# A change to a kernel

A Trainium2 kernel in raw Bass. Each change is traced through the code before it is run; then its result is given, and at the end why.

## The inputs

From the reference program:

~~~python
D_MODEL = 2048
BATCH = 1
SEQ = 256
DEPTH = 1
ATT_HEADS = 16
ATT_KV_HEADS = 2
HEAD_DIM = 64
ATT_WIDTH = ATT_HEADS * HEAD_DIM
KV_WIDTH = ATT_KV_HEADS * HEAD_DIM
GROUP = ATT_HEADS // ATT_KV_HEADS
WINDOW = 128
BLOCK = 128
ROT_DIM = HEAD_DIM // 4
ROPE_THETA = 500000.0
HG_HEADS = 8
HG_EXPAND = 128
HG_HEAD_V = 128
HG_F_WIDTH = HG_HEADS * HG_EXPAND
HG_V_WIDTH = HG_HEADS * HG_HEAD_V
CHUNK = 64
N_LB = DEPTH + 1
FFN_HIDDEN = ((8 * D_MODEL // 3 + 255) // 256) * 256
N_MOD = 6
IN_COLS = ATT_WIDTH + 2 * KV_WIDTH + 2 * HG_F_WIDTH + 2 * HG_V_WIDTH + 2 * D_MODEL
EPS = 1e-6
PLE_DIM = 256
ATT_HEAD_DIM = 64
ATT_WIDTH_2 = D_MODEL // 2
ATT_HEADS_2 = ATT_WIDTH_2 // ATT_HEAD_DIM
BAND_CHUNKS = 9
MAX_REL_DIST = 256
GLA_HEADS = 4
GLA_WIDTH = D_MODEL // 2
GLA_DV = GLA_WIDTH // GLA_HEADS
GLA_KEY_WIDTH = GLA_WIDTH // 2
GLA_DK = GLA_KEY_WIDTH // GLA_HEADS
GLA_GATE_RANK = 16
GLA_GATE_TAU = 16.0
MIX_WIDTH = ATT_WIDTH_2 + GLA_WIDTH
D_FF = 5632
CONV_WIDTH = 3
def setup_inputs(seed=0):
    out = dict(first_inputs(seed))
    for name, value in second_inputs(seed + 1).items():
        if name != "x":
            out[name + "_2"] = value
    return out
def setup_inputs(seed=0):
    import zlib
    import numpy as np
    out = dict(_drawn_inputs(seed))
    spreads = {}
    factors = {'attn_sinks': 2.68,
     'hg_lower_bounds': 3.502,
     'gla_norm_w_2': 3.563,
     'b_ffn_conv_2': 4.668,
     'norm_ple_w_2': 27.221,
     'att_rel_bias_2': 3.854}
    for name, (base, spread) in spreads.items():
        noise = np.random.default_rng([zlib.crc32(name.encode()), seed]).standard_normal(out[name].shape)
        drawn = base * np.exp(spread * noise) if base else spread * noise
        out[name] = __import__('jax').numpy.asarray(drawn.astype(out[name].dtype))
    for name, factor in factors.items():
        out[name] = (out[name] * factor).astype(out[name].dtype)
    return out
~~~

## The kernel

This version passes the check below. Parts that the changes do not touch are left out, as marked.

~~~python
from contextlib import ExitStack, contextmanager
import numpy as np
import concourse.bass as bass
from concourse import mybir
from concourse.alu_op_type import AluOpType as ALU
ACT = mybir.ActivationFunctionType
AX_X = mybir.AxisListType.X
F32 = mybir.dt.float32
F32R = mybir.dt.float32r
I32 = mybir.dt.int32
P = 128
TOK = 256
TT = TOK // P
D = 2048
KD = D // P
# ... lines 16 to 18 left out
ATT_H, KV_H, HD = 16, 2, 64
# ... lines 20 to 22 left out
CHUNK = 64
# ... lines 24 to 133 left out
        after = self.split_turn
# ... lines 135 to 167 left out
class Plan:
    def __init__(self):
        self.n, self.split, self.fill, self.q, self.mod_units = 0, 0, [0] * 4, [0, 0], 0
        full = (KD, COLS)
        half = (ATT_W // P, COLS)
        self.first = Phase(self, 1, [full, full, (KD, 2 * KV_W), full], quarters=True)
        self.mix_in = Phase(self, 1, [None] * 4 + [full] * 7
                            + [full, half] * (2 * D // COLS) + [full] * (D // COLS),
                            mod=[0] * 4 + [2, 2, 2, 1, 1, 2, 2] + [0] * 4 + [2, 1] * 3
                            + [3, 1] * 3 + [4, 4, 4, 3])
        self.up1, self.down1 = [], []
        for _, n in FFN_PARTS:
            self.up1.append(Phase(self, n, [full, full]))
            self.down1.append(Phase(self, 2, [(4 * n, COLS), (4 * n, COLS)], mod=[0, 4]))
        self.mix_in2 = Phase(self, 1, [full] * 8 + [None] + [full] * 4
                             + [half] * (D // COLS))
        self.mix_out2 = Phase(self, D // COLS // 2, [half, half], pair0=1)
        self.proj = [Phase(self, 1, [(2 * PLE // P, COLS // 2)] * 2, pair0=1, tight=True)]
        self.up2, self.down2 = [], []
        for _, n in FFN_PARTS:
            self.up2.append(Phase(self, n, [full, full]))
            self.down2.append(Phase(self, 2, [(4 * n, COLS), (4 * n, COLS)]))
        self.proj.append(Phase(self, 1, [(2 * PLE // P, COLS // 2)] * 2, tight=True))
        self.ple = Phase(self, 1, [full] * (D // COLS))
ALL_BANKS = (1, 1, 1, 1)
SIDE = {
    (5, 0): [("rope", ALL_BANKS)],
    (5, 1): [("rope4", (1, 0, 0, 0))],
    (5, 2): [("attn0_s0", ALL_BANKS)],
    (6, 0): [("mod_in0", (0, 0, 0, 1))],
    (6, 1): [("attn0_t0", ALL_BANKS)],
    (6, 2): [("attn0_s1", ALL_BANKS)],
    (7, 0): [("attn0_v0", (1, 0, 0, 0))],
    (7, 1): [("attn0_t1", ALL_BANKS)],
    (7, 2): [("attn0_s2", ALL_BANKS)],
    (8, 0): [("attn0_v1", (1, 0, 0, 0))],
    (8, 1): [("attn0_t2", ALL_BANKS)],
    (8, 2): [("attn0_s3", ALL_BANKS)],
    (9, 0): [("attn0_v2", (1, 0, 0, 0)), ("mod_in1", (0, 0, 0, 1))],
    (9, 1): [("attn0_t3", ALL_BANKS)],
    (10, 0): [("attn0_v3", (1, 0, 0, 0))],
    (10, 1): [("att0", ALL_BANKS)],
    (10, 2): [("diag0", ALL_BANKS)],
    (11, 0): [("level0", ALL_BANKS)],
    (11, 1): [("mod_in2", (0, 0, 0, 1))],
    (11, 2): [("level1", ALL_BANKS)],
    (12, 1): [("level2", ALL_BANKS)],
    (13, 1): [("level3", ALL_BANKS)],
    (13, 2): [("level4", ALL_BANKS)],
    (15, 0): [("level5", ALL_BANKS)],
    (16, 1): [("rec0_k", ALL_BANKS)],
    (17, 0): [("rec0_u0", (1, 1, 0, 0)), ("rec0_u1", (0, 0, 1, 1))],
    (17, 1): [("rec0_u2", (1, 1, 0, 0))],
    (17, 2): [("rec0_o", ALL_BANKS)],
    (19, 0): [("heads0", ALL_BANKS)],
    (19, 2): [("mod_in3", (0, 0, 0, 1))],
    (20, 1): [("mod_in4", (0, 0, 0, 1))],
    (21, 2): [("mod_in5", (0, 0, 0, 1))],
    (23, 2): [("mod_in6", (0, 0, 0, 1))],
    (25, 2): [("mod_in7", (0, 0, 0, 1))],
    (26, 0): [("merged_a", ALL_BANKS)],
    (26, 1): [("merged_b", (1, 1, 0, 0))],
    (27, 0): [("merged_c", (1, 1, 0, 0))],
    (27, 2): [("mod_in8", (0, 0, 0, 1))],
    (28, 1): [("mod_in9", (0, 0, 0, 1))],
    (29, 1): [("mod_in10", (0, 0, 0, 1))],
    (30, 1): [("mod_in11", (0, 0, 0, 1))],
}
LEVEL_EXP = {(10, 2): 0, (11, 0): 1, (11, 2): 2, (12, 1): 3, (13, 0): 4, (14, 0): 5}
LEVEL_FACTORS = {(10, 2): 0, (11, 1): 1, (12, 0): 2, (13, 0): 3, (13, 1): 4, (14, 1): 5}
LEVEL_GRAM = {(11, 0): 0, (11, 2): 1, (12, 1): 2, (13, 1): 3, (13, 2): 4, (15, 0): 5}
SCORES = {(5, 2): 0, (6, 2): 1, (7, 2): 2, (8, 2): 3}
TURN = {(6, 1): 0, (7, 1): 1, (8, 1): 2, (9, 1): 3}
VALUES = {(7, 0): 0, (8, 0): 1, (9, 0): 2, (10, 0): 3}
MOD_SUM = {(6, 0): 0, (9, 0): 1, (11, 1): 2, (19, 2): 3, (20, 1): 4, (21, 2): 5, (23, 2): 6, (25, 2): 7,
           (27, 2): 8, (28, 1): 9, (29, 1): 10, (30, 1): 11}
MERGED = [("merged_a", b) for b in range(4)] + [("merged_b", b) for b in range(2)] + [("merged_c", b) for b in range(2)]
SIDE_2 = {
    (2, 1): [("conv", ALL_BANKS)],
    (4, 0): [("low_rank", (0, 1, 0, 0))],
    (4, 2): [("attn1_s0", ALL_BANKS)],
    (5, 1): [("attn1_t0", ALL_BANKS)],
    (5, 2): [("attn1_s1", ALL_BANKS)],
    (6, 0): [("attn1_v0", (1, 0, 0, 0))],
    (6, 1): [("attn1_t1", ALL_BANKS)],
    (6, 2): [("attn1_s2", ALL_BANKS)],
    (7, 0): [("attn1_v1", (1, 0, 0, 0))],
    (7, 1): [("attn1_t2", ALL_BANKS)],
    (7, 2): [("attn1_s3", ALL_BANKS)],
    (9, 0): [("attn1_v2", (1, 0, 0, 0))],
    (9, 1): [("attn1_t3", ALL_BANKS)],
    (9, 2): [("gate", (1, 1, 0, 0))],
    (10, 0): [("attn1_v3", (1, 0, 0, 0))],
    (10, 1): [("att1", ALL_BANKS)],
    (11, 2): [("gla", (1, 1, 0, 0)), ("rec1_k", (0, 0, 1, 1))],
    (12, 1): [("ple", (1, 0, 0, 0))],
    (13, 0): [("rec1_u0", (1, 1, 0, 0)), ("rec1_u1", (0, 0, 1, 1))],
    (13, 1): [("rec1_u2", (1, 1, 0, 0))],
    (14, 0): [("rec1_o", ALL_BANKS)],
    (15, 1): [("heads1", ALL_BANKS)],
}
SCORES_2 = {(4, 2): 0, (5, 2): 1, (6, 2): 2, (7, 2): 3}
TURN_2 = {(5, 1): 0, (6, 1): 1, (7, 1): 2, (9, 1): 3}
VALUES_2 = {(6, 0): 0, (7, 0): 1, (9, 0): 2, (10, 0): 3}
def parts(phase, g):
    n = phase.end[g] - (phase.end[g - 1] if g else 0)
    return {8: [(0, 3), (3, 6), (6, 8)], 4: [(0, 2), (2, 4)], 0: []}[n]
def bank_uses(plan):
    uses = [("c", (1, 0, 0, 0)), ("norm0", (2, 2, 2, 2)), ("cols", (1, 0, 0, 0)), ("bias", (1, 0, 0, 0)),
            ("ada", (4, 0, 0, 0)), ("first_kv", (0, 1, 0, 0)), ("first_qh", (0, 0, 1, 1))]
    for at in sorted(SIDE):
        uses += SIDE[at]
    uses += [
        ("norm1", (2, 2, 2, 2)), ("up1_0", (FFN_PARTS[0][1],) * 4), ("mod_down0", (0, 0, 0, 2)),
        ("up1_1", (FFN_PARTS[1][1],) * 4), ("mod_down1", (0, 0, 0, 2)),
        ("norm2", (2, 2, 2, 2))]
    for at in sorted(SIDE_2):
        uses += SIDE_2[at]
    return uses + [
        ("norm3", (2, 2, 2, 2)), ("up2_0", (FFN_PARTS[0][1],) * 4),
        ("up2_1", (FFN_PARTS[1][1],) * 4),
        ("norm4", (2, 2, 2, 2))]
UNCOUNTED = ("first_kv", "first_qh", "up1_0", "up1_1", "up2_0", "up2_1")
def bank_bases(plan):
    at, full, base, full_base = [0] * 4, [0] * 4, {}, {}
    for name, uses in bank_uses(plan):
        base[name], full_base[name] = tuple(at), tuple(full)
# ... lines 295 to 299 left out
def turns(eng, n, first=0):
    if n == first + 1:
        yield first
    else:
        with eng.Fori(first, n) as i:
            yield i
def build_program(nc, a, out):
    plan = Plan()
    bank0, bank_full0 = bank_bases(plan)
    with ExitStack() as ctx:
# ... lines 310 to 312 left out
        def sem(name):
            if name not in sems:
                sems[name] = ctx.enter_context(nc.semaphore(name))
            return sems[name]
# ... lines 317 to 319 left out
        h_both = sb("h_both", [P, 2, KD, TOK], F32R)
        h_hi, h_lo = h_both[:, 0, :, :], h_both[:, 1, :, :]
# ... lines 322 to 438 left out
        pairs = ctx.enter_context(nc.psum_tensor("psum", [P, 4, COLS], F32))
        psum = [pairs[:, 2 * n:2 * n + 2, :] for n in range(2)]
        bank = ctx.enter_context(nc.psum_tensor("bank", [P, 4, COLS], F32))
# ... lines 442 to 449 left out
        bank_full = [sem(f"bank_full{n}") for n in range(4)]
# ... lines 451 to 466 left out
        def filled(name, b, k=0):
            return bank_full0[name][b] + k + 1
# ... lines 469 to 478 left out
        def mod_bias_uses(ph, i, n):
            first, per = [0, 0], [0, 0]
            for other, *_ in MODS:
# ... lines 482 to 487 left out
                first = [f + other.iters * x for f, x in zip(first, now)]
            b = mod_buffer(ph, n)
            before = sum(mod_buffer(ph, m) == b for m in range(n))
            return first[b] + i * per[b] + before + 1
        def load_mod(sp, ph, i, j, q):
# ... lines 493 to 495 left out
            if q % 4 == 0:
                s_ = ph.mod_sum(i, n) + 1 - ph.buffers
                if ph.iters > 1 or s_ > 0:
                    sp.wait_ge(sem("mod_summed"), s_)
                if ph.iters > 1:
                    sp.sem_inc(sem("slot_seen"), 1)
# ... lines 502 to 506 left out
            if ph.iters > 1:
                sp.sem_inc(sem("slot_seen"), 1)
            sp.dma_start(raw[:, j % 4], cut(w_ada, (q % 4) * KU, KU, g * COLS, COLS)
                         ).then_inc(raw_full[j % 4], 16)
        def add_mod(dve, ph, i, q, number, inc):
            n = q // 4
            place_ = mod_place(ph, n)
            j = number // 2
            acc = mod_acc[place_][:, mod_buffer(ph, n), :]
            done = 3 * (ph.mod_base + i * ph.mod_units + q)
            dve.wait_ge(raw_full[j % 4], 16 * (ph.fill0[j % 4] + i * ph.per[j % 4] + ph.occ[j] + 1))
            if q % 4 == 0:
                s_ = ph.mod_sum(i, n) + 1 - ph.buffers
                if ph.iters > 1 or s_ > 0:
                    dve.wait_ge(sem("mod_summed"), s_)
                dve.wait_ge(mod_b_full[mod_buffer(ph, n)], 16 * mod_bias_uses(ph, i, n))
            else:
                before = next(x[0] for x in ph.items if x[1:] == ("mod", q - 1))
                dve.wait_ge(split_lo, 8 + 2 * (ph.n0 + i * ph.turn) + before + 1)
            for k in range(KU):
                cc = cols[:, ROW["c"] + (q % 4) * KU + k:ROW["c"] + (q % 4) * KU + k + 1]
                if k:
                    dve.wait_ge(sem("mod_order"), done + k)
                start = mod_b[place_][:, mod_buffer(ph, n), :] if q % 4 == 0 and k == 0 else acc
                ins = nc.vector.scalar_tensor_tensor(acc, raw[:, j % 4, k, :], cc, start,
                                                     ALU.mult, ALU.add)
                if k < KU - 1:
                    ins.then_inc(sem("mod_order"), 1)
                else:
                    ins.then_inc(split_lo, inc)
        def sum_pe(pe, acc, o, as_rows):
            if as_rows:
                return pe.matmul(o, ones[:], acc, start=True, stop=True, skip_group_check=True)
            for f in range(4):
                part = slice(f * P, (f + 1) * P)
                mm = pe.matmul(o[:, f:f + 1], acc[:, part], ones[:, 0:1], start=(f == 0), stop=(f == 3),
                               skip_group_check=True)
            return mm
        def mod_bank(ph, i, n):
            name = mod_of(ph)
            if name == "mod_in":
                return f"mod_in{n}", 0
            return name, i * len(ph.sums) + n
        def mod_pe(pe, ph, i, g, only=None):
            for n, due in enumerate(ph.sums):
                if (due != g) if only is None else n != only:
                    continue
                place_ = mod_place(ph, n)
                b = mod_buffer(ph, n)
                stage, k = mod_bank(ph, i, n)
                pe.wait_ge(split_lo, ph.mod_done(i, n))
                pe.wait_ge(bank_free[3], fill(stage, 3, k))
                o = bank[:, 3, :]
                sum_pe(pe, mod_acc[place_][:, b, :], o, not 12 <= MOD_COLUMNS[mod_of(ph)][n] < 20
                       ).then_inc(bank_full[3], 1)
                pe.wait_ge(bank_full[3], filled(stage, 3, k))
                pe.sem_inc(sem("mod_summed"), 1)
        def mod_dve(dve, ph, i, g, only=None):
            for n, due in enumerate(ph.sums):
                if (due != g) if only is None else n != only:
                    continue
                stage, k = mod_bank(ph, i, n)
                dve.wait_ge(bank_full[3], filled(stage, 3, k))
                c = MOD_COLUMNS[mod_of(ph)][n]
                if 12 <= c < 20:
                    ins = nc.vector.tensor_copy(mod_cols[:, 4 * c:4 * c + 4], bank[:, 3, 0:4])
                else:
                    dst = gate_row[:, bass.ds((c % 4 + i) * COLS, COLS)]
                    ins = nc.vector.tensor_tensor(dst, dst, bank[:, 3, :], ALU.mult)
                ins.then_inc(bank_free[3], 1)
        def load_phase(sp, ph, source):
            with turns(sp, ph.iters) as i:
                for j, (g, k0, nk, ncol) in enumerate(ph.units):
                    if g == "mod":
                        load_mod(sp, ph, i, j, k0)
                        continue
                    sp.wait_ge(split_lo, 2 * ph.unit_number(i, j) + 2)
                    if ph.iters > 1:
                        sp.sem_inc(sem("slot_seen"), 1)
                    b = ph.buffer(j)
                    sp.dma_start(raw[:, b, 0:nk, 0:ncol], source(i, g, k0, nk, ncol)
                                 ).then_inc(raw_full[b], 16)
        def split_w_hi(act, ph, i, first, last):
            for idx in range(first, last):
                m, slot, inc, _, rs, h, full, ncol = ph.half(i, idx)
                act.wait_ge(raw_full[rs], full)
                act.wait_ge(w_used, m + 1)
                nc.scalar.activation(w_hi[:, slot, :, 0:ncol], raw[:, rs, 2 * h:2 * h + 2, 0:ncol],
                                     ACT.Copy).then_inc(split_hi, inc)
        def split_w_lo(dve, ph, i, first, last):
            for idx in range(first, last):
                m, slot, _, _, rs, h, full, ncol = ph.half(i, idx)
                for kind, turn, n, number, inc in ph.vector_items(i, idx):
                    if kind == "mod":
                        add_mod(dve, ph, turn, n, number, inc)
                        continue
                    dve.wait_ge(split_hi, m + 1)
                    nc.vector.tensor_tensor(w_lo[:, slot, :, 0:ncol],
                                            raw[:, rs, 2 * h:2 * h + 2, 0:ncol],
                                            w_hi[:, slot, :, 0:ncol].bitcast(F32),
                                            ALU.subtract).then_inc(split_lo, inc)
        def span(ph, g, final=False, part=None):
            first = (ph.end[g - 1] if g else 0) + 4
            last = ph.end[g] + 4
            if part is not None:
                first, last = first + part[0], first + part[1]
            if final:
                first, last = min(first, len(ph.halves)), min(last, len(ph.halves))
            return first, last
        def products(pe, ph, i, g, hi, lo, k_first=0, transposed=False, ready=None,
                     hidden=None, part=None):
            ps = psum[ph.pair[g]]
            start, stop = (ph.end[g - 1] if g else 0), ph.end[g]
            part = part or (0, stop - start)
            if part[0] == 0:
                pe.wait_ge(psum_free[ph.pair[g]], ph.free(i, g))
            for idx in range(start + part[0], start + part[1]):
                _, slot, inc, m, _, _, _, ncol = ph.half(i, idx)
                pe.wait_ge(split_lo, 8 + m + 1)
                if hidden and hidden[2] == 0 and idx % 2 == 0:
                    pe.wait_ge(hidden[0], hidden[1] + ph.halves[idx][3] // 4)
                if ready:
                    tile_ready(pe, ready, (k_first + ph.halves[idx][3]) // 2)
                for kk in range(2):
                    k = k_first + ph.halves[idx][3] + kk
                    first = idx == start and kk == 0
                    last = idx == stop - 1 and kk == 1
                    wh, wl = w_hi[:, slot, kk, :], w_lo[:, slot, kk, :]
                    if not transposed:
                        for t in range(TT):
                            o = ps[:, t, 0:ncol]
                            xh, xl = hi[:, k, t * P:(t + 1) * P], lo[:, k, t * P:(t + 1) * P]
                            pe.matmul(o, xh, wh[:, 0:ncol], start=first, stop=False,
                                      skip_group_check=True)
                            pe.matmul(o, xh, wl[:, 0:ncol], start=False, stop=False,
                                      skip_group_check=True)
                            mm = pe.matmul(o, xl, wh[:, 0:ncol], start=False, stop=last,
                                           skip_group_check=True)
                    else:
                        for f in range(-(-ncol // P)):
                            n = min(P, ncol - f * P)
                            o = ps[0:n, f // 2, (f % 2) * TOK:(f % 2 + 1) * TOK]
                            fh, fl = wh[:, f * P:f * P + n], wl[:, f * P:f * P + n]
                            pe.matmul(o, fh, hi[:, k, :], start=first and f % 2 == 0, stop=False,
                                      skip_group_check=True)
                            pe.matmul(o, fh, lo[:, k, :], start=False, stop=False,
                                      skip_group_check=True)
                            mm = pe.matmul(o, fl, hi[:, k, :], start=False, stop=last,
                                           skip_group_check=True)
                mm.then_inc(w_used, inc)
        x_t = tokbuf[:].rearrange("p t d -> p (t d)").rearrange("p (k t) -> p k t", t=TOK)
        def first_products(pe, q, g):
            ph = plan.first
            for h in range(2):
                idx = 2 * (len(ph.groups) * q + g) + h
                _, slot, inc, m, _, _, _, ncol = ph.half(0, idx)
                pe.wait_ge(sem("first_lo"), 2 * q + h + 1)
                pe.wait_ge(split_lo, 8 + m + 1)
                for kk in range(2):
                    k = ph.halves[idx][3] + kk
                    begin, end = k == 0, k == KD - 1
                    wh, wl = w_hi[:, slot, kk, :], w_lo[:, slot, kk, :]
                    if g < 3:
                        for t in range(TT):
                            o = psum[g][:, t, :] if g < 2 else bank[:, 1, t * ncol:(t + 1) * ncol]
                            xh, xl = h_hi[:, k, t * P:(t + 1) * P], h_lo[:, k, t * P:(t + 1) * P]
                            pe.matmul(o, xh, wh[:, 0:ncol], start=begin and (g < 2 or t == 0), stop=False,
                                      skip_group_check=True)
                            pe.matmul(o, xh, wl[:, 0:ncol], start=False, stop=False,
                                      skip_group_check=True)
                            mm = pe.matmul(o, xl, wh[:, 0:ncol], start=False, stop=end,
                                           skip_group_check=True)
                    else:
                        for f in range(4):
                            o = bank[:, 2 + f // 2, (f % 2) * TOK:(f % 2 + 1) * TOK]
                            fh, fl = wh[:, f * P:(f + 1) * P], wl[:, f * P:(f + 1) * P]
                            pe.matmul(o, fh, h_hi[:, k, :], start=begin and f % 2 == 0, stop=False,
                                      skip_group_check=True)
                            pe.matmul(o, fh, h_lo[:, k, :], start=False, stop=False,
                                      skip_group_check=True)
                            mm = pe.matmul(o, fl, h_hi[:, k, :], start=False, stop=end,
                                           skip_group_check=True)
                mm.then_inc(w_used, inc)
        def ada_sum_pe(pe, q):
            pe.wait_ge(sem("ada_used"), 4 + 8 * (q + 1))
            pe.wait_ge(bank_free[0], fill("ada", 0, q))
            for n in range(8):
                mm = pe.matmul(bank[:, 0, n:n + 1], ada_acc[:, q % 2, n // 4, (n % 4) * P:(n % 4 + 1) * P],
                               ones[:, 0:1], start=(n == 0), stop=(n == 7), skip_group_check=True)
            mm.then_inc(bank_full[0], 1)
        def ada_dve(dve, q, u):
            n = 8 * q + u
            acc = ada_acc[:, q % 2]
            dve.wait_ge(ada_full[u % 4], 32 * (2 * q + u // 4 + 1))
            if u == 0 and q >= 2:
                dve.wait_ge(bank_full[0], filled("ada", 0, q - 2))
            for kk in range(2):
                k = 2 * u + kk
                cc = cols[:, ROW["c"] + k:ROW["c"] + k + 1]
                if k == 0:
                    ins = nc.vector.tensor_scalar(acc, ada_raw[:, u % 4, kk], cc, None, ALU.mult)
# ... lines 708 to 715 left out
        def first_h_dve(dve, chain, q):
            dve.wait_ge(bank_full[0], filled("ada", 0, q))
# ... lines 718 to 749 left out
        def first_unit(q, g):
            at = 2 * (len(plan.first.groups) * q + g)
            return at, at + 2
        def proj_products(pe, n):
            ph = plan.proj[n]
            for idx in range(len(ph.halves)):
# ... lines 756 to 760 left out
                for k in range(2):
                    wh, wl = w_hi[:, slot, k, 0:COLS // 2], w_lo[:, slot, k, 0:COLS // 2]
                    for t in range(TT):
                        o = psum[ph.pair[j]][:, t, c * COLS // 2:(c + 1) * COLS // 2]
                        xh, xl = p_hi[:, k, t * P:(t + 1) * P], p_lo[:, k, t * P:(t + 1) * P]
                        pe.matmul(o, xh, wh, start=k == 0 and c == 0, stop=False, skip_group_check=True)
                        pe.matmul(o, xh, wl, start=False, stop=False, skip_group_check=True)
                        mm = pe.matmul(o, xl, wh, start=False, stop=k == 1 and c == 1, skip_group_check=True)
                mm.then_inc(w_used, inc)
        def transpose_pe(pe, stage, src, tiles, r=None, first=0):
            for b in range(tiles // 2):
                transpose_pair_pe(pe, stage, src, b, r, first)
        def transpose_pair_pe(pe, stage, src, b, r=None, first=0):
            pe.wait_ge(bank_free[b % 4], fill(stage, b % 4, b // 4))
            for k in range(2):
                for t in range(TT):
                    o = bank[:, b % 4, (2 * k + t) * P:(2 * k + t + 1) * P]
                    tile = src[:, t, (first + 2 * b + k) * P:(first + 2 * b + k + 1) * P]
                    if r is None:
                        mm = pe.transpose(o, tile, ident[:])
                    else:
                        mm = pe.matmul(o, tile, diag[:, t, :], start=(k == 0 and t == 0),
                                       stop=(k == 1 and t == 1), skip_group_check=True)
            mm.then_inc(bank_full[b % 4], 1)
        def up_products(pe, ph, i, g, stage, ready=None, part=(0, 8)):
            region = pairs if g == 0 else bank
            if part[0] == 0:
# ... lines 788 to 790 left out
                if g:
                    for b in range(4):
                        pe.wait_ge(bank_free[b], fill(stage, b, i))
            start, stop = (ph.end[g - 1] if g else 0), ph.end[g]
            def half(idx, fs):
                _, slot, inc, m, *_ = ph.half(i, idx)
                pe.wait_ge(split_lo, 8 + m + 1)
                for kk in range(2):
                    k = ph.halves[idx][3] + kk
                    first = idx == start and kk == 0
                    last = idx == stop - 1 and kk == 1
                    for f in fs:
                        cols_ = slice(f * P, (f + 1) * P)
                        pe.matmul(region[:, f, :].rearrange("p (s t) -> p s t", s=2),
                                  w_hi[:, slot, kk, cols_], h_both[:, :, k, :], start=first, stop=False,
                                  skip_group_check=True)
                        mm = pe.matmul(region[:, f, TOK:], w_lo[:, slot, kk, cols_], h_both[:, 0, k, :],
                                       start=False, stop=last, skip_group_check=True)
                if 3 in fs:
                    mm.then_inc(w_used, inc)
# ... lines 811 to 820 left out
        def normed_products(pe, ph, stage, r, transposed=False, up=None):
            for b in range(4):
                transpose_pair_pe(pe, stage, x, b, r)
            for h in range(KD // 2):
                if up:
                    up_products(pe, ph, 0, 0, up, ready=stage, part=(h, h + 1))
                else:
                    products(pe, ph, 0, 0, h_hi, h_lo, transposed=transposed, ready=stage, part=(h, h + 1))
                if h < 4:
                    transpose_pair_pe(pe, stage, x, 4 + h, r)
        def split_act(act, stage, hi, tiles, gain=None, shift=None, between=None, ahead=4):
            for b in range(tiles // 2):
                if between and b > ahead:
                    split_w_hi(act, between, 0, b - 1, b)
                if shift is not None:
                    act.wait_ge(sem(f"{stage}_scaled"), b + 1)
                    nc.scalar.activation(hi[:, 2 * b:2 * b + 2, :], tmp[:, b % 2, :, :], ACT.Copy
                                         ).then_inc(sem(f"{stage}_hi"), 1)
                    continue
                act.wait_ge(bank_full[b % 4], filled(stage, b % 4, b // 4))
                if gain is None:
                    nc.scalar.activation(hi[:, 2 * b:2 * b + 2, :],
                                         bank[:, b % 4, :].rearrange("p (k t) -> p k t", k=2),
                                         ACT.Copy).then_inc(sem(f"{stage}_hi"), 1)
                    continue
                for k in range(2):
                    f = 2 * b + k
                    nc.scalar.activation(hi[:, f, :], bank[:, b % 4, k * TOK:(k + 1) * TOK],
                                         ACT.Identity, scale=gain[:, f:f + 1]
                                         ).then_inc(sem(f"{stage}_hi"), 1)
            if between:
                split_w_hi(act, between, 0, 7, 8)
        def split_dve(dve, stage, hi, lo, tiles, gain=None, shift=None, between=None, ahead=4):
            def lower(b):
                dve.wait_ge(sem(f"{stage}_hi"), b + 1)
                nc.vector.tensor_tensor(lo[:, 2 * b:2 * b + 2, :], tmp[:, b % 2, :, :],
                                        hi[:, 2 * b:2 * b + 2, :].bitcast(F32), ALU.subtract
                                        ).then_inc(bank_free[b % 4], 1)
            if shift is not None:
                for b in range(tiles // 2):
                    dve.wait_ge(bank_full[b % 4], filled(stage, b % 4, b // 4))
                    if b >= 2:
                        dve.wait_ge(bank_free[(b - 2) % 4], emptied(stage, (b - 2) % 4, (b - 2) // 4))
# ... lines 864 to 868 left out
                    ins.then_inc(sem(f"{stage}_scaled"), 1)
# ... lines 870 to 877 left out
            for b in range(tiles // 2):
                if between and b > ahead:
                    split_w_lo(dve, between, 0, b - 1, b)
                if gain is None:
                    dve.wait_ge(sem(f"{stage}_hi"), b + 1)
                    nc.vector.tensor_tensor(lo[:, 2 * b:2 * b + 2, :],
                                            bank[:, b % 4, :].rearrange("p (k t) -> p k t", k=2),
                                            hi[:, 2 * b:2 * b + 2, :].bitcast(F32), ALU.subtract
                                            ).then_inc(bank_free[b % 4], 1)
                    continue
                dve.wait_ge(sem(f"{stage}_hi"), 2 * b + 2)
                for k in range(2):
                    f = 2 * b + k
                    ins = nc.vector.scalar_tensor_tensor(
                        lo[:, f, :], bank[:, b % 4, k * TOK:(k + 1) * TOK], gain[:, f:f + 1],
                        hi[:, f, :].bitcast(F32), ALU.mult, ALU.subtract)
# ... lines 894 to 896 left out
        def tile_ready(pe, stage, b):
            if isinstance(stage, list):
                stage, b = stage[b]
            pe.wait_ge(bank_free[b % 4], emptied(stage, b % 4, b // 4))
# ... lines 901 to 947 left out
        def scores_pe(pe, r, b, q, k, k_tile):
            for hh in range(4):
# ... lines 950 to 954 left out
                pe.matmul(o[:, 0:P], q[rows_, h // 2, 0:P], kk[:, 0:P], start=True, stop=False,
                          skip_group_check=True)
                mm = pe.matmul(o[:, P:3 * P], q[rows_, h // 2, P:2 * P], kk, start=False, stop=True,
                               skip_group_check=True)
                mm.then_inc(bank_full[hh], 1)
# ... lines 960 to 962 left out
        def softmax_dve(dve, chain, r, b, s, mask):
            if r == 1:
                dve.wait_ge(sem("toep_masked"), 1)
            for hh in range(4):
                h = 4 * b + hh
                dve.wait_ge(bank_full[hh], filled(f"attn{r}_s{b}", hh))
# ... lines 969 to 993 left out
        def turn_pe(pe, r, b, s):
            pe.wait_ge(sem(f"attn{r}_exp"), EXPS[r] * (b + 1))
            for hh in range(4):
                pe.wait_ge(bank_free[hh], fill(f"attn{r}_t{b}", hh))
                for n in range(3):
                    mm = pe.transpose(bank[:, hh, n * P:(n + 1) * P], s[:, hh, n * P:(n + 1) * P],
                                      ident[:])
                mm.then_inc(bank_full[hh], 1)
        def turn_act(act, r, b, p_):
            if b:
                act.wait_ge(bank_full[0], filled(f"attn{r}_v{b - 1}", 0))
            for hh in range(4):
                act.wait_ge(bank_full[hh], filled(f"attn{r}_t{b}", hh))
                nc.scalar.activation(p_[:, hh, :], bank[:, hh, 0:3 * P], ACT.Copy
                                     ).then_inc(bank_free[hh], 1)
        def values_pe(pe, r, b, p_, v):
# ... lines 1010 to 1012 left out
            for hh in range(4):
                c = (4 * b + hh) * HD if r == 1 else (4 * b + hh) // (ATT_H // KV_H) * HD
                lo_, hi_ = hh * HD, 4 * HD + hh * HD
                pe.matmul(bank[:, 0, lo_:lo_ + HD], p_[:, hh, 0:P], v[:, 0, c:c + HD],
                          start=(hh == 0), stop=False, skip_group_check=True)
                pe.matmul(bank[:, 0, hi_:hi_ + HD], p_[:, hh, P:2 * P], v[:, 0, c:c + HD],
                          start=False, stop=False, skip_group_check=True)
                mm = pe.matmul(bank[:, 0, hi_:hi_ + HD], p_[:, hh, 2 * P:3 * P], v[:, 1, c:c + HD],
                               start=False, stop=(hh == 3), skip_group_check=True)
            mm.then_inc(bank_full[0], 1)
        def values_dve(dve, chain, r, b):
# ... lines 1024 to 1028 left out
            dve.wait_ge(bank_full[0], filled(f"attn{r}_v{b}", 0))
            for t in range(TT):
                ins = nc.vector.tensor_tensor(
                    tokbuf[:, t, 4 * b * HD:4 * (b + 1) * HD].rearrange("p (h d) -> p h d", h=4),
                    bank[:, 0, 4 * HD * t:4 * HD * (t + 1)].rearrange("p (h d) -> p h d", h=4),
                    rden[:, r, b, t, :].unsqueeze(2).to_broadcast([P, 4, HD]), ALU.mult)
# ... lines 1035 to 1040 left out
        def recurrence_keys_pe(pe, r, ready):
# ... lines 1042 to 1044 left out
            for b in range(2 * heads // 4):
                o = KEY_BANK[r] + b
                pe.wait_ge(bank_free[o], fill(f"rec{r}_k", o))
                for n in range(4):
                    z = 4 * b + n
                    mm = pe.transpose(bank[:, o, n * P:(n + 1) * P],
                                      k[:, z // 2, (z % 2) * P:(z % 2 + 1) * P], ident[:])
                mm.then_inc(bank_full[o], 1)
        def recurrence_updates_pe(pe, r, chunks):
# ... lines 1054 to 1057 left out
            for c in chunks:
                t, ps = chunk_place(c)
                for n in range(2):
                    b = 2 * (c % 2) + n
                    pe.wait_ge(bank_free[b], fill(f"rec{r}_u{c}", b))
                    for hh in range(per_bank):
                        h = n * per_bank + hh
                        mm = pe.matmul(bank[:, b, hh * dv:(hh + 1) * dv], kt[ps, 2 * h + t, :],
                                       v[ps, t, h * dv:(h + 1) * dv], start=(hh == 0),
                                       stop=(hh == per_bank - 1), skip_group_check=True)
                    mm.then_inc(bank_full[b], 1)
        def recurrence_outputs_pe(pe, r):
# ... lines 1070 to 1073 left out
            for b in range(4):
                t, n = b // 2, b % 2
                for hh in range(per_bank):
                    h = n * per_bank + hh
                    part = slice(hh * dv, (hh + 1) * dv)
                    pe.matmul(bank[:, b, part], sc[:, 2 * h + t, :], v[:, t, h * dv:(h + 1) * dv],
                              start=(hh == 0), stop=False, skip_group_check=True)
                    for c in (2 * t, 2 * t + 1):
                        if c:
                            _, ps = chunk_place(c)
                            mm = pe.matmul(bank[ps, b, part], q[:, h, c * CHUNK:(c + 1) * CHUNK],
                                           st[c - 1][:, h * dv:(h + 1) * dv], start=False,
                                           stop=(hh == per_bank - 1), skip_group_check=True)
                mm.then_inc(bank_full[b], 1)
        def recurrence_keys_act(act, r):
            heads, dv, _, _, kt, _, _, _, sq = REC[r]
            for b in range(2 * heads // 4):
                o = KEY_BANK[r] + b
                act.wait_ge(bank_full[o], filled(f"rec{r}_k", o))
# ... lines 1093 to 1095 left out
        def recurrence_squares_act(act, r):
            for b in range(4):
                act.wait_ge(bank_full[b], filled(f"rec{r}_o", b))
            nc.scalar.activation(junk[:], bank[:].rearrange("p b c -> p (b c)"), ACT.Square
                                 ).then_inc(sem(f"rec{r}_sq"), 1)
        def recurrence_states_dve(dve, r, chunks):
            heads, dv, _, _, _, _, _, st, _ = REC[r]
            per_bank = COLS // dv
            for c in chunks:
                for n in range(2):
                    b = 2 * (c % 2) + n
                    dve.wait_ge(bank_full[b], filled(f"rec{r}_u{c}", b))
# ... lines 1108 to 1127 left out
        def recurrence_outputs_dve(dve, r):
# ... lines 1129 to 1131 left out
            for b in range(4):
                part = slice(b * COLS, (b + 1) * COLS)
                ins = nc.vector.tensor_tensor(
                    junk[:, part].rearrange("p (g v) -> p g v", v=dv),
                    bank[:, b, :].rearrange("p (g v) -> p g v", v=dv),
                    hstat[:, r, 1, b * per_bank:(b + 1) * per_bank].unsqueeze(2)
                    .to_broadcast([P, per_bank, dv]), ALU.mult)
# ... lines 1139 to 1142 left out
        def recurrence_pool(pool, chain, r, gain):
            heads, dv = REC[r][0], REC[r][1]
            for t in range(TT):
                g = tokbuf[:, t, D // 2:].rearrange("p (h v) -> p h v", v=dv)
                chain(nc.gpsimd.tensor_tensor(g, g, gain[:].unsqueeze(1).to_broadcast([P, heads, dv]),
# ... lines 1148 to 1194 left out
        def _(sp):
# ... lines 1196 to 1201 left out
            def load_first(q, g):
                ph = plan.first
# ... lines 1204 to 1273 left out
        def _(act):
# ... lines 1275 to 1281 left out
            for b in range(KD // 2):
                act.wait_ge(bank_full[b % 4], filled("norm0", b % 4, b // 4))
# ... lines 1284 to 1286 left out
            ph = plan.first
# ... lines 1288 to 1324 left out
            for g in range(4, len(ph.groups)):
                for s, part in enumerate(parts(ph, g)):
# ... lines 1327 to 1373 left out
                    if at == (5, 0):
                        for b in range(4):
                            act.wait_ge(bank_full[b], filled("rope", b))
# ... lines 1377 to 1379 left out
                    if at == (5, 1):
                        act.wait_ge(bank_full[0], filled("rope4", 0))
# ... lines 1382 to 1399 left out
                    if at == (22, 0):
                        act.wait_ge(sem("mod_summed"), FIRST_PLACE)
# ... lines 1402 to 1454 left out
            for g in range(len(ph.groups)):
                for s, part in enumerate(parts(ph, g)):
# ... lines 1457 to 1475 left out
                    if at == (4, 1):
                        act.wait_ge(bank_full[1], filled("low_rank", 1))
                        nc.scalar.activation(gate_lr[:], bank[0:RANK, 1, 0:TOK], ACT.Copy).then_inc(bank_free[1], 1)
                    if g <= 12 and s == 2:
# ... lines 1480 to 1499 left out
                        else:
                            act.wait_ge(bank_full[3], filled("attn1_s3", 3))
                            nc.scalar.activation(vg[:, :, (g - 11) * COLS:(g - 10) * COLS], ps[:], ACT.Copy
                                                 ).then_inc(free, 1)
                    if at == (12, 0):
                        act.wait_ge(bank_full[1], filled("gate", 1))
# ... lines 1506 to 1626 left out
        def _(dve):
            chain = Chain(dve, "dve_order")
            dve.sem_inc(split_lo, 8)
            dve.sem_inc(psum_free[0], 1)
            dve.sem_inc(psum_free[1], 1)
            for b in range(4):
                dve.sem_inc(bank_free[b], 1)
            dve.sem_inc(sem("hid_product"), 1)
            dve.sem_inc(sem("conv_tap0"), 1)
            dve.sem_inc(sem("ada_used"), 4)
            dve.wait_ge(bank_full[0], filled("c", 0))
            nc.vector.tensor_copy(cols[:, 0:KD], bank[:, 0, 0:KD]).then_inc(bank_free[0], 1)
            dve.wait_ge(bank_free[0], emptied("c", 0))
            def late_columns_dve():
                dve.wait_ge(bank_full[0], filled("cols", 0))
                nc.vector.tensor_copy(cols[:, KD:N_ROWS], bank[:, 0, KD:N_ROWS]).then_inc(bank_free[0], 1)
                dve.wait_ge(bank_free[0], emptied("cols", 0))
                dve.wait_ge(bank_full[0], filled("bias", 0))
                nc.vector.tensor_copy(bias_cols[:], bank[:, 0, 0:2 * KD]).then_inc(bank_free[0], 1)
                dve.wait_ge(bank_free[0], emptied("bias", 0))
            ph = plan.first
# ... lines 1648 to 1702 left out
            def pick(stage, sc, mask, nbanks):
                for b in range(nbanks):
                    dve.wait_ge(bank_full[b], filled(stage, b))
                    nc.vector.copy_predicated(
                        sc[:, 4 * b:4 * b + 4, :],
                        mask.bitcast(I32).unsqueeze(1).to_broadcast([P, 4, P]),
# ... lines 1709 to 1717 left out
            for g in range(4, len(ph.groups)):
                for s, part in enumerate(parts(ph, g)):
# ... lines 1720 to 1736 left out
                    if at in MOD_SUM:
                        mod_dve(dve, ph, 0, g, MOD_SUM[at])
# ... lines 1739 to 1796 left out
                    if g > 26 and at == (g, 2):
                        c = g - 27
                        part_ = slice(c * COLS, (c + 1) * COLS)
                        pair, gate_ = ph.pair[g], gate_row[:, part_].unsqueeze(1).to_broadcast([P, TT, COLS])
# ... lines 1801 to 1815 left out
            dve.sem_inc(psum_free[pair], 1)
# ... lines 1817 to 1822 left out
            for part, (g0, n) in enumerate(FFN_PARTS):
                ph = plan.up1[part]
                def up1_dve(i, begun=0):
# ... lines 1826 to 1830 left out
                    for n_ in range(2):
                        dve.sem_inc(psum_free[n_], 1)
# ... lines 1833 to 1837 left out
                    for b in range(4):
                        dve.sem_inc(bank_free[b], 1)
# ... lines 1840 to 1851 left out
                def down1_dve(i):
                    for g in range(2):
# ... lines 1854 to 1861 left out
                        if part == 1:
# ... lines 1863 to 1870 left out
                            nc.vector.tensor_tensor(
                                y, whole[:], gate_row[:, bass.ds(i * 2 * COLS + g * COLS, COLS)].unsqueeze(1)
                                .to_broadcast([P, TT, COLS]), ALU.mult).then_inc(sem("y_gated"), 1)
# ... lines 1874 to 1888 left out
            for g in range(len(ph.groups)):
                for s, part in enumerate(parts(ph, g)):
# ... lines 1891 to 1901 left out
                    if at == (9, 2):
                        for f in range(GLA_H):
                            if f % 2 == 0:
                                dve.wait_ge(bank_full[f // 2], filled("gate", f // 2))
# ... lines 1906 to 1916 left out
                    if at == (10, 1):
# ... lines 1918 to 1928 left out
                        nc.vector.tensor_tensor(
                            k_end[:].rearrange("p h (c e) -> p (h c) e", e=CHUNK),
                            chunks[:, :, CHUNK - 1:CHUNK].to_broadcast([P, GLA_H * TOK // CHUNK, CHUNK]), chunks,
                            ALU.subtract).then_inc(sem("gla_diff"), 1)
                    if at == (2, 2):
                        for b in range(4):
                            dve.wait_ge(bank_full[b], filled("conv", b))
# ... lines 1936 to 1979 left out
            for part, (g0, n) in enumerate(FFN_PARTS):
                ph = plan.up2[part]
                def up2_dve(i, begun=0):
                    for g in range(2):
# ... lines 1984 to 1988 left out
                        if g == 0:
                            for n_ in range(2):
                                dve.sem_inc(psum_free[n_], 1)
                        else:
                            for b in range(4):
                                dve.sem_inc(bank_free[b], 1)
# ... lines 1995 to 2025 left out
            for g in range(last):
# ... lines 2027 to 2033 left out
                nc.vector.tensor_tensor(tokbuf[:, :, part], xs,
                                        out_row[:, part].unsqueeze(1).to_broadcast([P, TT, COLS]), ALU.mult
# ... lines 2036 to 2057 left out
        def _(pool):
            chain = Chain(pool, "pool_order")
            pool.sem_inc(sem("hid_lo"), 1)
            pool.sem_inc(sem("hid2_lo"), 1)
            pool.sem_inc(sem("hid_ready"), 1)
# ... lines 2063 to 2100 left out
            pool.sem_inc(sem("masks_ready"), 1)
            pool.wait_ge(sem("trig"), 1)
            for g in range(2):
                pool.wait_ge(psum_free[g], plan.first.freed(0, g))
            pool.wait_ge(bank_free[1], emptied("first_kv", 1))
            nh = ATT_H + 2 * KV_H
            for t in range(TT):
                one = qk_tok[:, t, :, 0:ROT_HALF]
                two = qk_tok[:, t, :, ROT_HALF:2 * ROT_HALF]
                sin = trig[:, 0, t, :].unsqueeze(1).to_broadcast([P, nh, ROT_HALF])
                cos = trig[:, 1, t, :].unsqueeze(1).to_broadcast([P, nh, ROT_HALF])
# ... lines 2112 to 2120 left out
            for n, half in enumerate(LEVELS):
# ... lines 2122 to 2128 left out
                mid = b_[:, :, half - 1:half].to_broadcast([P, nb, half])
# ... lines 2130 to 2136 left out
            nc.gpsimd.tensor_tensor(
                fac[1][:].rearrange("p h (c e) -> p (h c) e", e=CHUNK),
                chunks[:, :, CHUNK - 1:CHUNK].to_broadcast([P, HG_H * TOK // CHUNK, CHUNK]), chunks,
# ... lines 2140 to 2150 left out
            first = tokbuf[:, :, 0:COLS]
            nc.gpsimd.tensor_tensor(first, first, part_b[:], ALU.add).then_inc(sem("merged_sum"), 1)
# ... lines 2153 to 2195 left out
        def _(pe):
            pe.sem_inc(w_used, 4)
# ... lines 2198 to 2201 left out
            def gram(stage, stationary, moving, nbanks):
                for b in range(nbanks):
                    pe.wait_ge(bank_free[b], fill(stage, b))
                    for n in range(4):
                        z = 4 * b + n
                        part = slice((z % 2) * P, (z % 2 + 1) * P)
                        mm = pe.matmul(bank[:, b, n * P:(n + 1) * P], stationary[:, z // 2, part],
                                       moving[:, z // 2, part], start=(n == 0), stop=(n == 3),
                                       skip_group_check=True)
                    mm.then_inc(bank_full[b], 1)
# ... lines 2212 to 2223 left out
            for n in range(2):
                pe.wait_ge(psum_free[n], plan.first.free(0, n))
# ... lines 2226 to 2233 left out
            for g in range(4, len(ph.groups)):
                for s, part in enumerate(parts(ph, g)):
# ... lines 2236 to 2244 left out
                    if at in ((5, 0), (5, 1)):
                        pe.wait_ge(sem("roped"), 4)
                        for b in (range(4) if s == 0 else (4,)):
                            name = "rope" if b < 4 else "rope4"
                            pe.wait_ge(bank_free[b % 4], fill(name, b % 4))
                            for n in range(2):
                                for t in range(TT):
                                    pair = 2 * b + n
                                    mm = pe.transpose(
# ... lines 2254 to 2256 left out
                            mm.then_inc(bank_full[b % 4], 1)
                    if at in VALUES:
                        values_pe(pe, 0, VALUES[at], pt, v_tok)
                    if at in MOD_SUM:
                        mod_pe(pe, ph, 0, g, MOD_SUM[at])
# ... lines 2262 to 2288 left out
                    if at == (19, 0):
                        pe.wait_ge(sem("heads0_ready"), 1)
                        transpose_pe(pe, "heads0", tokbuf, HG_W // P, first=D // 2 // P)
# ... lines 2292 to 2294 left out
                    if at == (26, 1):
                        pe.wait_ge(sem("merged_sum"), 3)
                        transpose_pe(pe, "merged_b", tokbuf, 4, first=8)
                    if at == (27, 0):
                        pe.wait_ge(sem("merged_sum"), 4)
                        transpose_pe(pe, "merged_c", tokbuf, 4, first=12)
# ... lines 2301 to 2321 left out
            for g in range(1, len(ph.groups)):
                for s, part in enumerate(parts(ph, g)):
# ... lines 2324 to 2340 left out
                    if at == (9, 2):
                        pe.wait_ge(bank_free[1], emptied("low_rank", 1))
                        pe.wait_ge(sem("w_up_g_full"), 16)
                        for f in range(GLA_H):
                            if f % 2 == 0:
                                pe.wait_ge(bank_free[f // 2], fill("gate", f // 2))
                            mm = pe.matmul(bank[:, f // 2, (f % 2) * TOK:(f % 2 + 1) * TOK],
                                           w_up_g[:, f * P:(f + 1) * P], gate_lr[:], start=(f % 2 == 0),
                                           stop=(f % 2 == 1), skip_group_check=True)
                            if f % 2:
                                mm.then_inc(bank_full[f // 2], 1)
# ... lines 2352 to 2364 left out
                    if at == (4, 0):
# ... lines 2366 to 2368 left out
                        for k in range(KD):
                            pe.matmul(o, lr_hi[:, k, :], h_hi[:, k, :], start=k == 0, stop=False,
                                      skip_group_check=True)
                            pe.matmul(o, lr_hi[:, k, :], h_lo[:, k, :], start=False, stop=False,
                                      skip_group_check=True)
                            mm = pe.matmul(o, lr_lo[:, k, :], h_hi[:, k, :], start=False, stop=k == KD - 1,
                                           skip_group_check=True)
                        mm.then_inc(bank_full[1], 1)
# ... lines 2377 to 2387 left out
                    if at == (15, 1):
                        pe.wait_ge(sem("heads1_ready"), 1)
                        transpose_pe(pe, "heads1", tokbuf, GLA_W // P, first=A2 // P)
# ... lines 2391 to 2417 left out
            for t in range(TT):
                o = psum[ph.pair[last]][:, t, :]
                used = 0
                for idx in range(ph.end[last] - 4, ph.end[last]):
# ... lines 2422 to 2425 left out
                    for kk in range(2):
# ... lines 2427 to 2429 left out
                        pe.matmul(o, xh, wh, start=False, stop=False, skip_group_check=True)
                        pe.matmul(o, xh, wl, start=False, stop=False, skip_group_check=True)
                        mm = pe.matmul(o, xl, wh, start=False, stop=k == KD - 1, skip_group_check=True)
                if t == 0:
                    mm.then_inc(sem("ple_tile"), 1)
                else:
                    mm.then_inc(w_used, used)
# ... lines 2437 to 2458 left out
~~~

## The check

Each version is built for the chip and then run in the instruction-level simulator with its race detector on. The run must end, and the outputs must be finite and agree with the reference within bounds. A version can fail by a data race, a semaphore race, a deadlock, NaN or inf, wrong values, a read of memory that it has not written, or a refusal by the build. The simulator fills memory that was never written with NaN and refuses most reads of bytes that still belong to an earlier tile. The race detector takes semaphore waits and drains, with what follows from them, as order. Queue order serves between TensorE's matmuls and transposes, except in the row-tile case below; on another engine it does not order a compute instruction's write after an earlier compute instruction's read, whatever the distance. It also counts as data races, when nothing orders them, two engines on one PSUM bank and 32-partition quadrant, reads included; two matmuls from different row tiles of one tiling mode into one bank and quadrant; and two Pool instructions in which different Q7 cores both read or both write the same 16 partitions, the cores being counted from each operand's start partition. A wait on an engine's compute instruction covers its earlier compute instructions. Most reads of SBUF or PSUM bytes last written under another tensor's name are refused, padding included.

## Change 1, to the kernel above

~~~diff
--- before.py
+++ after.py
@@ -647,11 +647,10 @@
                             n = min(P, ncol - f * P)
                             o = ps[0:n, f // 2, (f % 2) * TOK:(f % 2 + 1) * TOK]
                             fh, fl = wh[:, f * P:f * P + n], wl[:, f * P:f * P + n]
-                            pe.matmul(o, fh, hi[:, k, :], start=first and f % 2 == 0, stop=False,
+                            both = o.unsqueeze(1).to_broadcast([n, 2, TOK])
+                            pe.matmul(o, fl, hi[:, k, :], start=first and f % 2 == 0, stop=False,
                                       skip_group_check=True)
-                            pe.matmul(o, fh, lo[:, k, :], start=False, stop=False,
-                                      skip_group_check=True)
-                            mm = pe.matmul(o, fl, hi[:, k, :], start=False, stop=last,
+                            mm = pe.matmul(both, fh, h_both[:, :, k, :], start=False, stop=last,
                                            skip_group_check=True)
                 mm.then_inc(w_used, inc)
         x_t = tokbuf[:].rearrange("p t d -> p (t d)").rearrange("p (k t) -> p k t", t=TOK)
~~~

### Trace

1. The single hunk is in `products`, in the `transposed` branch. Three matmuls per `(kk, f)` become two.
   - The first is now `fl` with `hi[:, k, :]` into `o`, and it carries `start=first and f % 2 == 0`.
   - The second is `fh` with `h_both[:, :, k, :]` into `both`, which is `o.unsqueeze(1).to_broadcast([n, 2, TOK])`. It carries `stop=last`.
   - Touched: the two-bank `ps` of `psum[ph.pair[g]]`, `w_hi`, `w_lo` and `h_both`. `mm.then_inc(w_used, inc)` stays.

2. Shapes. `h_both` is `[P, 2, KD, TOK]` F32R, so `h_both[:, :, k, :]` is `[128, 2, 256]`, with 512 moving columns. The stationary operand is at most 128 columns. `up_products` already feeds this same operand as moving, so it is legal at the 512 maximum. `o` is `ps[0:n, f // 2, (f % 2) * 256 : ...]`, 1 KiB of one bank. `both` names 2 x 256 elements over that 1 KiB, the middle dim having step 0, and so stays in one bank.

3. Does the start flag still clear the right bits?
   - idx = start, kk=0, f=0: the `fl` matmul has start=True, clears the bank's bits and writes columns 0..255.
   - f=1: start=False, bits on columns 256..511 are clear, so it overwrites.
   - f=2 starts the second bank and f=3 follows as f=1 did.
   - The `both` matmul comes after `fl` on the same columns, so every bit it meets is set and it must add.
   - At a middle trip, k=7, nothing starts. At k=15, kk=1, stop=last has no effect on the bits.
   The flags hold.

4. Are the operands written in time? `fl` is now read first, and `pe.wait_ge(split_lo, 8 + m + 1)` precedes both kk trips. The subtraction in `split_w_lo` waits for `split_hi`, so both halves of the slot are ready. `h_lo` is now read through `h_both`; it is the same tensor name, and `tile_ready` waits for `emptied`, an increment posted by the instruction that writes `lo`. Where `ready` is absent, `lo` was read at this place already.

5. Does the replacement of `hi`/`lo` by `h_both` change data? `normed_products` passes `h_hi, h_lo`, and those are `h_both[:, 0]` and `h_both[:, 1]`. Other transposed callers are in omitted lines, so nothing is concluded about them. For the printed call the values are identical, with `k_first=0`.

6. Slot release: `mm` is now the `both` matmul, the last of the half. Matmuls complete in program order, so `w_used` still covers the `fl` reads. The count per half is unchanged, and so are the waits of `split_w_hi`.

7. What does the step-0 output compute? Wanted: o[t] = old + fh·hi[t] + fh·lo[t]. Column t and column 256+t of one instruction address the same fp32 word. Per-element accumulation in stream order would give both additions. An evaluation of the instruction as a whole (read the output pattern, add the 512-column result, write back) gives both copies the same old value; the later copy then lands as old + fh·lo[t], and fh·hi[t] is lost. The Trainium skill states add-or-overwrite per element between matmuls, and does not say what a matmul naming one element twice does. For DMA it warns that repeated destination elements lose additions, but that is another mechanism.

8. Size of the error in the second case: `lo` is the rounding remainder of `hi`, so fh·lo is a tiny correction and fh·hi is nearly the entire product. Each of the 16 k trips would drop its main term, leaving fl·hi + fh·lo. Results would be finite and near zero, feeding the transposed projections. No wait or count would notice.

9. Does the printed code give any evidence about the output form? `up_products` uses the same moving operand but sends it to `region[:, f, :].rearrange("p (s t) -> p s t", s=2)`, two disjoint halves of a bank. No printed matmul has an output with a repeated element, so the form is new here. A build refusal of a zero-step output is possible too, but no printed rule states one.

10. Races: all writes stay on TensorE, in the same banks, full-row tiles, behind `psum_free`. Readers wait on the same completions. No race or deadlock arises.

11. Weighing: everything but the repeated-element accumulation closes. That access, `both`, has no closing line. The forecast is that the repeated destination keeps one addend per element and the outputs come out finite but wrong; a clean pass through streaming accumulation remains a serious alternative, with a build refusal behind it.

Verdict before the run: it gives wrong values (chance of passing: 42 in 100).

### Result

The version was refused by the build.

~~~text
AssertionError: Matmult output 0 (psum): the access pattern [[2048, 128], [0, 2], [1, 256]] ([step, count] pairs, steps in elements) names some elements more than once. No semaphore wait can go between two writes of one instruction, and bass does not define which of them stays (an accumulating DMA loses additions). Name each element once, or split the instruction into several, each waiting for the one before to complete.
  line 2455, in kernel: build_program(nc, args, out)
  line 2194, in build_program: @block.tensor
  line 2243, in _: products(pe, ph, 0, g, h_hi, h_lo, transposed=4 <= g < 7, part=part)
  line 653, in products: mm = pe.matmul(both, fh, h_both[:, :, k, :], start=False, stop=last,
~~~

## Why change 1 failed

Another version passed the same check. Against the failing version (the hunks that bear on the fault; 3 others are left out):

~~~diff
--- before.py
+++ after.py
@@ -647,10 +646,11 @@
                             n = min(P, ncol - f * P)
                             o = ps[0:n, f // 2, (f % 2) * TOK:(f % 2 + 1) * TOK]
                             fh, fl = wh[:, f * P:f * P + n], wl[:, f * P:f * P + n]
-                            both = o.unsqueeze(1).to_broadcast([n, 2, TOK])
-                            pe.matmul(o, fl, hi[:, k, :], start=first and f % 2 == 0, stop=False,
+                            pe.matmul(o, fh, hi[:, k, :], start=first and f % 2 == 0, stop=False,
                                       skip_group_check=True)
-                            mm = pe.matmul(both, fh, h_both[:, :, k, :], start=False, stop=last,
+                            pe.matmul(o, fh, lo[:, k, :], start=False, stop=False,
+                                      skip_group_check=True)
+                            mm = pe.matmul(o, fl, hi[:, k, :], start=False, stop=last,
                                            skip_group_check=True)
                 mm.then_inc(w_used, inc)
         x_t = tokbuf[:].rearrange("p t d -> p (t d)").rearrange("p (k t) -> p k t", t=TOK)
~~~

The builder refuses the output operand of the new second matmul. `o` is `ps[0:n, f // 2, (f % 2) * TOK:(f % 2 + 1) * TOK]`, that is n partitions by 256 columns. `both = o.unsqueeze(1).to_broadcast([n, 2, TOK])` puts a dimension of count 2 and step 0 in front of those columns. With n = 128 this is the pattern `[[2048, 128], [0, 2], [1, 256]]` of the message: the row step 2048 is 4 x 512 fp32 elements of `pairs`. It makes 512 writes per partition over 256 elements, so each element is named twice.

The rule comes from the message: an instruction's output may not name an element more than once, because no semaphore wait can go between two writes of one instruction, and which write stays is not defined. The message names the line `mm = pe.matmul(both, fh, h_both[:, :, k, :], start=False, stop=last,`, reached from the call with `transposed=4 <= g < 7`.

The repair drops `both` and issues `fh` with `hi[:, k, :]`, `fh` with `lo[:, k, :]` and `fl` with `hi[:, k, :]`, each into plain `o`. Every output then names an element once, and the `lo` product is added by a separate matmul. That cures the fault: the passing version no longer depends on how a repeated element accumulates.

On a chip. The build refuses this version, so no program exists and nothing reaches a chip.

The trace in hindsight. The trace found the right operand but chose the wrong outcome. Step 7 saw that columns t and 256+t fall on the same fp32 word, then weighed two ways of evaluating it, and step 8 built wrong values on one of them. Step 9 set the refusal aside because no printed rule stated it. The forecast thus ranked a refusal below the other outcomes, though the check lists a refusal by the build among the ways a version can fail.

Two things pointed the other way. `up_products` sends the same kind of moving operand to `region[:, f, :].rearrange("p (s t) -> p s t", s=2)`, two disjoint halves of a bank, and the Trainium skill's page "DMA: Bandwidth & Descriptors" tells authors to name each destination element once. That page speaks of DMA only, so it supports suspicion of the form, not the exact assertion.

Step 5 left the other callers open. The call in the message is printed there with `h_hi, h_lo`, the same data as `h_both`. Its arithmetic on columns and start flags recounts correctly.

To carry over. When a matmul's output is given a broadcast dimension so that a wider moving operand fits, write out its [step, count] pairs: a step of 0 with a count above 1 names elements twice and this builder refuses it, whatever the accumulate flags.
